# A change to a kernel

A Trainium2 kernel in Tile for eight cores. Each change is traced through the code before it is run; then its result is given, and at the end why.

## The inputs

From the reference program:

~~~python
D_MODEL = 1024
BATCH = 1
SEQ = 1024
DEPTH = 1
MIX_WIDTH = D_MODEL
CONV_WIDTH = MIX_WIDTH // 2
CONV_GROUPS = 8
CONV_K = 3
RET_WIDTH = MIX_WIDTH - CONV_WIDTH
RET_HEADS = 4
RET_HEAD_DIM = RET_WIDTH // RET_HEADS
RET_CHUNK = 128
ROPE_BASE = 10000.0
D_FF = 4 * D_MODEL
NORM_EPS = 1e-6
IN_COLS = 3 * CONV_WIDTH + 4 * RET_WIDTH
kernel_name = "hymba_conv_retention_hybrid"
_drawn_inputs = setup_float32
def setup_float32(seed: int = 0) -> dict:
    key = jax.random.key(0)
    ks = jax.random.split(key, 11)
    f32 = jnp.float32
    x = jax.random.normal(ks[0], (BATCH, SEQ, D_MODEL), f32)
    norm1_g = 1.0 + 0.05 * jax.random.normal(ks[1], (D_MODEL,), f32)
    w_in = jax.random.normal(ks[2], (D_MODEL, IN_COLS), f32) * D_MODEL ** -0.5
    conv_w = jax.random.normal(ks[3], (CONV_K, CONV_WIDTH), f32) * CONV_K ** -0.5
    conv_norm_g = 1.0 + 0.05 * jax.random.normal(ks[4], (CONV_WIDTH,), f32)
    ret_norm_g = 1.0 + 0.05 * jax.random.normal(ks[5], (RET_WIDTH,), f32)
    w_out = jax.random.normal(ks[6], (MIX_WIDTH, D_MODEL), f32) * MIX_WIDTH ** -0.5
    norm2_g = 1.0 + 0.05 * jax.random.normal(ks[7], (D_MODEL,), f32)
    w_up = jax.random.normal(ks[8], (D_MODEL, D_FF), f32) * D_MODEL ** -0.5
    w_down = jax.random.normal(ks[9], (D_FF, D_MODEL), f32) * D_FF ** -0.5
    final_norm_g = 1.0 + 0.05 * jax.random.normal(ks[10], (D_MODEL,), f32)
    return {"x": x, "norm1_g": norm1_g, "w_in": w_in, "conv_w": conv_w,
            "conv_norm_g": conv_norm_g, "ret_norm_g": ret_norm_g, "w_out": w_out,
            "norm2_g": norm2_g, "w_up": w_up, "w_down": w_down,
            "final_norm_g": final_norm_g}
def setup_float32(seed=0):
    import zlib
    import numpy as np
    out = dict(_drawn_inputs(seed))
    spreads = {}
    factors = {'ret_norm_g': 3.195, 'conv_norm_g': 2.812}
    for name, (base, spread) in spreads.items():
        noise = np.random.default_rng([zlib.crc32(name.encode()), seed]).standard_normal(out[name].shape)
        drawn = base * np.exp(spread * noise) if base else spread * noise
        out[name] = __import__('jax').numpy.asarray(drawn.astype(out[name].dtype))
    for name, factor in factors.items():
        out[name] = (out[name] * factor).astype(out[name].dtype)
    return out
def setup_inputs():
    return {k: jnp.asarray(v).astype(jnp.bfloat16) for k, v in setup_float32(0).items()}
~~~

## The kernel

This version passes the check below.

~~~python
import numpy as np
import ml_dtypes
from concourse import mybir, bass
from concourse.libnrt import PhysicalAddress, get_dma_mask_from_physical, logical_to_physical_core_id
from concourse.kernels.custom_comms.operand import DstId, remote_transfer
BF = mybir.dt.bfloat16
F32 = mybir.dt.float32
AF = mybir.ActivationFunctionType
ALU = mybir.AluOpType
ET = mybir.EngineType
EPS = 1e-6
def input_shard_spec():
    return {
        "x": (None, "hbm", None),
        "w_up": (None, "hbm"),
        "w_down": (None, "hbm"),
        "final_norm_g": ("hbm",),
    }
def _tables():
    bf = lambda a: np.ascontiguousarray(a.astype(np.float32)).astype(ml_dtypes.bfloat16)
    ident = np.eye(128)
    swap = np.zeros((128, 128))
    for j in range(128):
        swap[(j + 64) % 128, j] = 1.0
    ones = np.full((128, 128), 1.0 / 128)
    blk = np.kron(np.eye(2), np.full((64, 64), 1.0 / 64))
    cst = bf(np.concatenate([ident, swap, ones, blk], axis=1))
    inv = 1.0 / (10000.0 ** (np.arange(64) / 64.0))
    cs = np.zeros((2, 128, 1024))
    for half in range(2):
        ang = inv[:, None] * (np.arange(512) + 512 * half)[None, :]
        cs[half, :, :512] = np.concatenate([np.cos(ang)] * 2, axis=0)
        cs[half, :, 512:] = np.concatenate([-np.sin(ang), np.sin(ang)], axis=0)
    dec = np.zeros((4, 128, 640))
    zeta = np.zeros((4, 128, 5), np.float32)
    r = np.arange(512)
    for h in range(4):
        lg = np.log(1.0 - 2.0 ** (-5.0 - h))
        f = r[None, :128] - np.arange(128)[:, None]
        dec[h, :, :128] = np.where(f >= 0, np.exp(lg * np.maximum(f, 0)), 0.0) * 128 ** -0.5
        dec[h, :, 128:] = np.exp(lg * (r - 511.0))[None, :]
        zeta[h, :, :4] = (np.exp(lg * (511.0 - r)) * 128 ** -0.5).reshape(4, 128).T
        zeta[h, :, 4] = np.exp(lg * 512.0)
    every = np.concatenate([np.kron(np.ones((n, n)), np.eye(128 // n)) for n in (4, 2)], axis=1)
    return cst, bf(cs.reshape(256, 1024)), bf(dec.reshape(512, 640)), zeta.reshape(512, 5), bf(every)
def _phys(lg, arm):
    return logical_to_physical_core_id(lg, arm.node_id_4, trn_type="TRN2")
def _engines(arm, targets):
    base = arm.logical % 128 - arm.logical % 8
    me = arm.pa.phys
    phs = [_phys(base + t, arm) for t in targets]
    legal = [get_dma_mask_from_physical(me, p) for p in phs]
    per = 16 // len(targets)
    order = sorted(range(len(targets)), key=lambda i: bin(legal[i]).count("1"))
    taken, masks = 0, [0] * len(targets)
    narrow = 0
    for l in legal:
        if bin(l).count("1") < 16:
            narrow |= l
    for i in order:
        free = legal[i] & ~taken
        pick = [e for e in range(16) if free >> e & 1 and not narrow >> e & 1]
        pick += [e for e in range(16) if free >> e & 1 and narrow >> e & 1]
        if bin(legal[i]).count("1") < 16:
            pick = [e for e in range(16) if free >> e & 1]
        pick = pick[:per]
        masks[i] = sum(1 << e for e in pick)
        taken |= masks[i]
    return [(PhysicalAddress.from_phys(p), m) for p, m in zip(phs, masks)]
def _spread_engines(arm):
    me = arm.logical % 8
    base = arm.logical % 128 - me
    phs = [_phys(base + t, arm) for t in range(8)]
    legal = [get_dma_mask_from_physical(arm.pa.phys, p) for p in phs]
    far = 0xffff
    for l in legal:
        far &= l
    split = lambda m: [sum(1 << e for e in es) for es in zip(*[iter([e for e in range(16) if m >> e & 1])] * 2)]
    groups = {True: split(0xffff & ~far), False: split(far)}
    if any(len(g) != 4 for g in groups.values()):
        return _engines(arm, list(range(8)))
    masks = [groups[l == 0xffff][(t ^ me) % 4] for t, l in enumerate(legal)]
    if any(masks[a] & masks[b] for a in range(8) for b in range(a)):
        return _engines(arm, list(range(8)))
    return [(PhysicalAddress.from_phys(p), m) for p, m in zip(phs, masks)]
def _gather_masks(arm):
    base = arm.logical % 128 - arm.logical % 8
    return [get_dma_mask_from_physical(_phys(base + t, arm), _phys(base, arm)) for t in range(8)]
def _gather_parts(arm, n):
    m = _gather_masks(arm)[arm.logical % 8]
    es = [e for e in range(16) if m >> e & 1]
    return [sum(1 << e for e in es[q::n]) for q in range(n)]
def _xfer(pa, mask, sem, src, dst):
    return remote_transfer(dst_ids=[DstId(rid=pa.rid, pnc=pa.pnc)], dma_engine_mask=mask,
                           remote_sem=sem.sem, src=src, dst=dst)
def kernel(tc, ins, outs):
    nc = tc.nc
    out = outs[0][0]
    x = ins["x"][0]
    cst_np, cs_np, dec_np, zeta_np, every_np = _tables()
    cst_d = nc.inline_tensor(cst_np, name="cst_d")
    cs_d = nc.inline_tensor(cs_np, name="cs_d")
    dec_d = nc.inline_tensor(dec_np, name="dec_d")
    zeta_d = nc.inline_tensor(zeta_np, name="zeta_d")
    every_d = nc.inline_tensor(every_np, name="every_d")
    PE, ACT, DVE, POOL, SP = nc.tensor, nc.scalar, nc.vector, nc.gpsimd, nc.sync
    SYNC = mybir.DependencyInfo(mybir.DependencyClass.Sync, mybir.DependencyReason.DATA)
    with tc.sbuf_pool(name="sb", bufs=1) as sb, tc.psum_pool(name="ps", bufs=8) as ps:
        def bank(name, dt=F32, w=512):
            return ps.tile([128, w], dt, name=name, tag="b")
        flow = []
        def bulk(out_, in_, depth=3, after=()):
            d = SP.dma_start(out=out_, in_=in_)
            if len(flow) >= depth:
                tc.add_manual_dep(d.ins, flow[-depth].ins.name, SYNC, reason="pace")
            for a in after:
                tc.add_manual_dep(d.ins, a.ins.name, SYNC, reason="pace")
            flow.append(d)
            return d
        xq = [sb.tile([128, 2, 1024], BF, name=f"xq{i}", tag="big4", bufs=4) for i in range(2)]
        xt = [xq[t // 2][:, t % 2, :] for t in range(4)]
        cst = sb.tile([128, 512], BF, name="cst")
        g1v = sb.tile([8, 128], BF, name="g1v")
        ACT.dma_start(out=g1v[:], in_=ins["norm1_g"][:].rearrange("(k p) -> k p", p=128))
        for t, q in enumerate((SP, SP, ACT, SP)):
            q.dma_start(out=xt[t], in_=x[128 * t:128 * t + 128, :])
        nc.scalar.preload_act_table_set("natural_log_exp_and_others")
        ident, swap, ones, blk = (cst[:, 128 * i:128 * i + 128] for i in range(4))
        sin = sb.tile([128, 128], BF, name="sin")
        halo = sb.tile([128, 2], BF, name="halo")
        YR = sb.tile([128, 8, 128], BF, name="YR")
        YC = sb.tile([128, 8, 128], BF, name="YC")
        xr = [sb.tile([128, 512], BF, name=f"xr{s}") for s in range(2)]
        u2P = sb.tile([128, 4, 256], BF, name="u2P")
        ss2P = sb.tile([128, 5], F32, name="ss2P")
        hP = [sb.tile([128, 4, 256], BF, name=f"hP{g}") for g in range(4)]
        PARTS = ((2, 0, 0, 2, 0), (2, 0, 1, 2, 256), (4, 1, 0, 4, 512), (2, 1, 1, 2, 640), (4, 1, 2, 4, 896))
        gat = [sb.tile([128, 4 // g, 2 * g, 1 + 256 // g], F32, name=f"gat{t}") for t, (g, *_) in enumerate(PARTS)]
        warm = sb.tile([128, 512], BF, name="warm")
        DVE.memset(warm[:], 0.0)
        DVE.memset(cst[:, 0:128], 1.0)
        POOL.affine_select(out=cst[:, 0:128], in_=cst[:, 0:128], pattern=[[-1, 128]], compare_op=ALU.is_equal,
                           fill=0.0, base=0, channel_multiplier=1)
        DVE.memset(sin[:], 0.0)
        DVE.memset(halo[:], 0.0)
        eps = sb.tile([128, 1], F32, name="eps")
        DVE.memset(eps[:], EPS)
        pid = SP.partition_id()
        half = SP.snap(pid % 2, min_val=0, max_val=1)
        head = SP.snap(pid // 2, min_val=0, max_val=3)
        hc = SP.snap(head * 128, min_val=0, max_val=384)
        win = ins["w_in"][:].rearrange("(k p) c -> p k c", p=128)
        wz = {}
        wpair = {}
        def load_w(nm, j):
            if nm in "kv":
                wpair["q" if nm == "k" else "g"] = w2 = sb.tile([128, 2, 8, 128], BF, name="wz_" + nm, tag="big4", bufs=4)
                wz[nm] = w2[:, 0]
            elif nm in wpair:
                wz[nm] = wpair[nm][:, 1]
            else:
                wz[nm] = sb.tile([128, 8, 128], BF, name="wz_" + nm)[:]
            bulk(wz[nm], win[:, :, bass.ds(hc + j * 512, 128)], depth=4)
        vec = sb.tile([9, 128], BF, name="vec")
        cs = sb.tile([128, 1024], BF, name="cs")
        dec = sb.tile([128, 640], BF, name="dec")
        zeta = sb.tile([128, 5], F32, name="zeta")
        load_w("k", 4)
        load_w("q", 3)
        load_w("v", 5)
        SP.dma_start(out=cst[:, 128:512], in_=cst_d[:, 128:512])
        bulk(cs[:], cs_d[bass.ds(half * 128, 128), :], depth=4)
        SP.dma_start(out=zeta[:], in_=zeta_d[bass.ds(hc, 128), :])
        load_w("g", 6)
        bulk(dec[:], dec_d[bass.ds(hc, 128), :], depth=4)
        SP.dma_start(out=vec[0:4, :], in_=ins["norm2_g"][:].rearrange("(k p) -> k p", p=128)[bass.ds(half * 4, 4), :])
        SP.dma_start(out=vec[4:7, :], in_=ins["conv_w"][:, bass.ds(hc, 128)])
        SP.dma_start(out=vec[7:8, :], in_=ins["conv_norm_g"][:].rearrange("(a c) -> a c", a=1)[:, bass.ds(hc, 128)])
        SP.dma_start(out=vec[8:9, :], in_=ins["ret_norm_g"][:].rearrange("(a c) -> a c", a=1)[:, bass.ds(hc, 128)])
        load_w("cc", 1)
        load_w("ch", 2)
        load_w("cb", 0)
        wo = sb.tile([128, 8, 512], BF, name="wo")
        wov = ins["w_out"][:].rearrange("(k p) c -> p k c", p=128)
        for kk in (4, 0):
            bulk(wo[:, kk:kk + 4, :], wov[:, kk:kk + 4, bass.ds(half * 512, 512)], depth=2)
        gfg = {g: sb.tile([128, 512 // g], BF, name=f"gf{g}") for g in (4, 2)}
        every = sb.tile([128, 256], BF, name="every")
        with tc.collective(
            replica_groups=[list(range(8))], sems=16,
            shared_outs=[t[:] for t in (sin, halo, YR, YC, *xr, u2P, ss2P, *hP, *gat)],
        ) as cc:
            s_state, s_halo, s_yr, s_yc, s_x, s_u, s_ss = cc.sems[0:7]
            s_h, s_gat = cc.sems[7:11], cc.sems[11:16]
            def pair_send(src, dst, sem, first_only=False):
                for arm in tc.SwitchCoreId([ET.Pool], n=256):
                    me = arm.logical % 8
                    if first_only and me % 2:
                        cc.wait_inc(sem, 16, acquire=[dst])
                        continue
                    (pa, mask), = _engines(arm, [me ^ 1])
                    cc.remote_dma_fused([_xfer(pa, mask, sem, src, dst)])
                if not first_only:
                    cc.wait_inc(sem, 16, acquire=[dst])
            def spread(src, dst, sem):
                for arm in tc.SwitchCoreId([ET.Pool], n=256):
                    me = arm.logical % 8
                    cc.remote_dma_fused([
                        _xfer(pa, mask, sem, src[:, 128 * (t // 2):128 * (t // 2) + 128], dst[:, me, :])
                        for t, (pa, mask) in enumerate(_spread_engines(arm))])
                cc.wait_inc(sem, 16, acquire=[dst[:]])
            def rms_rstd(dst, ss, n, power=-0.5):
                t = sb.tile(list(ss.shape), F32, name="lnt", tag="lnt", bufs=4)
                ACT.activation(t[:], ss, AF.Ln, bias=eps[:], scale=1.0 / n)
                ACT.activation(dst, t[:], AF.Exp, scale=power)
            xT = sb.tile([128, 8, 512], BF, name="xT", tag="big8", bufs=1)
            ss1 = sb.tile([128, 4], F32, name="ss1")
            rs = sb.tile([128, 4], F32, name="rs")
            def square(t, eng):
                junk = sb.tile([128, 1024], BF, name="junk", tag="t2", bufs=4)
                if eng is ACT:
                    ACT.activation(junk[:], xt[t], AF.Square, accum_out=ss1[:, t:t + 1])
                else:
                    DVE.tensor_tensor_reduce(junk[:], xt[t], xt[t], 1.0, 0.0, ALU.mult, ALU.add, accum_out=ss1[:, t:t + 1])
            def z_rows(z, nm, c0, w):
                for k in range(8):
                    PE.matmul(z, lhsT=wz[nm][:, k, :], rhs=xT[:, k, c0:c0 + w], start=(k == 0), stop=(k == 7))
            def z_tile(nm):
                z = bank("z" + nm)
                z_rows(z[:], nm, 0, 512)
                return z
            def halves(nm, between):
                z = bank("z" + nm)
                z_rows(z[:, 0:256], nm, 0, 256)
                between()
                z_rows(z[:, 256:512], nm, 256, 256)
                return z
            def zcopy(z, nm):
                zb = sb.tile([128, 512], BF, name="zb" + nm, tag="zb", bufs=2)
                ACT.copy(zb[:], z[:])
                return zb
            def swapped(zb, nm):
                sw = bank("sw" + nm)
                PE.matmul(sw[:], lhsT=swap, rhs=zb[:], start=True, stop=True)
                return sw
            def rotate(zb, sw, nm, eng):
                a = sb.tile([128, 512], BF, name="ra" + nm)
                b = sb.tile([128, 512], BF, name="rb" + nm)
                rot = sb.tile([128, 512], BF, name="rr" + nm)
                eng.tensor_tensor(a[:], zb[:], csr[:, 0:512], ALU.mult)
                DVE.tensor_tensor(b[:], sw[:], csr[:, 512:1024], ALU.mult)
                DVE.tensor_tensor(rot[:], a[:], b[:], ALU.add)
                return rot
            def group_sq(src, nm, c0, w):
                sq = sb.tile([128, w], BF, name="sq" + nm, tag="sqg", bufs=3)
                ACT.activation(sq[:], src[:, c0:c0 + w], AF.Square)
                return sq
            def group_rstd(dst, sq, mat, nm, c0, w):
                ms = bank("ms" + nm)
                PE.matmul(ms[:, 0:w], lhsT=mat, rhs=sq[:], start=True, stop=True)
                l = sb.tile([128, w], F32, name="l" + nm, tag="lg", bufs=2)
                ACT.activation(l[:], ms[:, 0:w], AF.Ln, bias=eps[:])
                ACT.activation(dst[:, c0:c0 + w], l[:], AF.Exp, scale=-0.5)
            f32t = lambda nm: sb.tile([128, 512], F32, name=nm, tag="f", bufs=5)
            bft = lambda nm: sb.tile([128, 512], BF, name=nm)
            with tc.manual_schedule(engines={ET.PE, ET.DVE, ET.Activation}):
                wp = bank("wp")
                for i in range(5):
                    PE.matmul(wp[:], lhsT=warm[:, 0:128], rhs=warm[:], start=True, stop=True)
                square(0, ACT)
                for t in range(4):
                    n = 5
                    tp, tq = bank("tp", BF, 1024), bank("tq", BF, 1024)
                    for k in range(8):
                        PE.transpose((tp if k < n else tq)[:, 128 * k:128 * k + 128], xt[t][:, 128 * k:128 * k + 128], ident)
                    if t == 0:
                        gp = bank("gp", BF, 1024)
                        PE.transpose(gp[:, 0:8], g1v[:], cst[0:8, 0:8])
                        g1T = sb.tile([128, 8], F32, name="g1T")
                        DVE.tensor_copy(g1T[:], gp[:, 0:8])
                    tv = tp[:].rearrange("p (k r) -> p k r", k=8)
                    c = slice(128 * t, 128 * t + 128)
                    DVE.tensor_tensor(xT[:, 0:n, c], tv[:, 0:n, :], g1T[:, 0:n].rearrange("p (k a) -> p k a", a=1).broadcast_to([128, n, 128]), ALU.mult)
                    for k in range(n, 8):
                        ACT.activation(xT[:, k, c], tq[:, 128 * k:128 * k + 128], AF.Copy, scale=g1T[:, k:k + 1])
                square(1, ACT)
                square(2, DVE)
                square(3, DVE)
                rms_rstd(rs[:], ss1[:], 1024)
                rh = sb.tile([128, 4], BF, name="rh")
                rl0 = sb.tile([128, 4], BF, name="rl0")
                DVE.tensor_copy(rh[:], rs[:])
                DVE.tensor_tensor(rl0[:], rs[:], rh[:], ALU.subtract)
                zk = halves("k", lambda: None)
                zbk = zcopy(zk, "k")
                rsb = sb.tile([128, 512], F32, name="rsb")
                zq = z_tile("q")
                rbp = bank("rbp")
                for t in range(4):
                    for i, p in enumerate((rh, rl0)):
                        PE.matmul(rbp[:, 128 * t:128 * t + 128], lhsT=p[:, t:t + 1].broadcast_to([128, 128]), rhs=ident, start=(i == 0), stop=(i == 1))
                ACT.copy(rsb[:], rbp[:])
                csr = sb.tile([128, 1024], BF, name="csr", tag="t2", bufs=4)
                DVE.tensor_tensor(csr[:].rearrange("p (j r) -> p j r", j=2), cs[:].rearrange("p (j r) -> p j r", j=2),
                                  rsb[:].rearrange("p (j r) -> p j r", j=1).broadcast_to([128, 2, 512]), ALU.mult)
                zbq = zcopy(zq, "q")
                zv = bank("zv")
                for t in range(4):
                    for k in range(8):
                        PE.matmul(zv[:, 128 * t:128 * t + 128], lhsT=xT[:, k, 128 * t:128 * t + 128], rhs=wz["v"][:, k, :],
                                  start=(k == 0), stop=(k == 7))
                    if t == 1:
                        swk = swapped(zbk, "k")
                kr = rotate(zbk, swk, "k", DVE)
                swq = swapped(zbq, "q")
                qr = rotate(zbq, swq, "q", POOL)
                rsb2 = sb.tile([128, 512], F32, name="rsb2")
                POOL.tensor_tensor(rsb2[:], rsb[:], rsb[:], ALU.mult)
                v = sb.tile([128, 4, 128], BF, name="v")
                for t in range(4):
                    ACT.activation(v[:, t, :], zv[:, 128 * t:128 * t + 128], AF.Copy, scale=rs[:, t:t + 1])
                vps = bank("vps", BF, 1024)
                PE.transpose(vps[:, 0:9], vec[:], cst[0:9, 0:9])
                vt = sb.tile([128, 9], F32, name="vt")
                DVE.tensor_copy(vt[:], vps[:, 0:9])
                taps = sb.tile([128, 3, 128], BF, name="taps")
                for j in range(3):
                    ACT.activation(taps[:, j, :], ident, AF.Copy, scale=vt[:, 4 + j:5 + j])
                kz = sb.tile([128, 4, 128], BF, name="kz")
                def key_rows():
                    kt = bank("kt", BF, 1024)
                    for t in range(4):
                        PE.transpose(kt[:, 128 * t:128 * t + 128], kr[:, 128 * t:128 * t + 128], ident)
                    DVE.tensor_tensor(kz[:], kt[:, 0:512].rearrange("p (t d) -> p t d", t=4),
                                      zeta[:, 0:4].rearrange("p (t a) -> p t a", a=1).broadcast_to([128, 4, 128]), ALU.mult)
                zg = halves("g", key_rows)
                zgs, ga, ge, gl, gd = f32t("zgs"), f32t("ga"), f32t("ge"), f32t("gl"), f32t("gd")
                DVE.tensor_tensor(zgs[:], zg[:], rsb[:], ALU.mult)
                st = bank("st")
                for i in (3, 0, 1, 2):
                    for t in range(i + 1):
                        PE.matmul(st[:, 128 * i:128 * i + 128], lhsT=kz[:, t, :], rhs=v[:, t, :], start=(t == 0), stop=(t == i))
                sout = sb.tile([128, 128], BF, name="sout")
                ACT.activation(sout[:], st[:, 384:512], AF.Copy, scale=zeta[:, 4:5])
                sc_in = sb.tile([128, 3, 128], BF, name="sc_in")
                ACT.copy(sc_in[:].rearrange("p t e -> p (t e)"), st[:, 0:384])
                sc = bank("sc")
                for i in range(4):
                    PE.matmul(sc[:, 128 * i:128 * i + 128], lhsT=kr[:, 128 * i:128 * i + 128], rhs=qr[:, 128 * i:128 * i + 128], start=True, stop=True)
                sm = sb.tile([128, 4, 128], BF, name="sm")
                DVE.tensor_tensor(sm[:], sc[:].rearrange("p (t r) -> p t r", t=4),
                                  dec[:, 0:128].rearrange("p (a r) -> p a r", a=1).broadcast_to([128, 4, 128]), ALU.mult)
                qy = bft("qy")
                POOL.tensor_tensor(qy[:], qr[:], dec[:, 128:640], ALU.mult)
                pair_send(sout[:], sin[:], s_state, first_only=True)
                for arm in tc.SwitchCoreId([ET.Pool], n=256):
                    me = arm.logical % 8
                    targets = [me, me ^ 1]
                    cc.remote_dma_fused([
                        _xfer(pa, mask, s_x, xt[me // 2][:, 512 * (t % 2):512 * (t % 2) + 512], xr[me % 2][:])
                        for t, (pa, mask) in zip(targets, _engines(arm, targets))])
                cc.wait_inc(s_x, 16, acquire=[xr[0][:], xr[1][:]])
                ACT.activation(ga[:], zgs[:], AF.Abs)
                ACT.activation(ge[:], ga[:], AF.Exp, scale=-1.0)
                ACT.activation(gl[:], ge[:], AF.Ln, bias=1.0)
                zcc = z_tile("cc")
                ccb = sb.tile([128, 512], F32, name="ccb")
                DVE.tensor_tensor(ccb[:], zcc[:], rsb2[:], ALU.mult)
                DVE.scalar_tensor_tensor(gd[:], zgs[:], 0.0, gl[:], ALU.min, ALU.subtract)
                o = bank("o")
                PE.matmul(o[:], lhsT=sin[:], rhs=qy[:], start=True, stop=False)
                for i in range(4):
                    c = slice(128 * i, 128 * i + 128)
                    if i:
                        PE.matmul(o[:, c], lhsT=sc_in[:, i - 1, :], rhs=qy[:, c], start=False, stop=False)
                    PE.matmul(o[:, c], lhsT=v[:, i, :], rhs=sm[:, i, :], start=False, stop=(i == 3))
                sqr = group_sq(o, "r", 0, 512)
                gs = bft("gs")
                ACT.activation(gs[:], gd[:], AF.Exp)
                sg = bft("sg")
                rr = bft("rr")
                zch = bank("zch")
                u = sb.tile([128, 512], BF, name="u")
                uh = sb.tile([128, 2], BF, name="uh")
                z_rows(zch[:, 256:512], "ch", 256, 256)
                group_rstd(rr, sqr, ones, "r", 0, 512)
                zch2 = bank("zch2")
                z_rows(zch2[:, 0:256], "ch", 0, 256)
                DVE.tensor_tensor(u[:, 256:512], zch[:, 256:512], ccb[:, 256:512], ALU.mult)
                DVE.tensor_copy(uh[:], u[:, 510:512])
                pair_send(uh[:], halo[:], s_halo, first_only=True)
                DVE.tensor_tensor(sg[:], zgs[:], gs[:], ALU.mult)
                DVE.tensor_tensor(u[:, 0:256], zch2[:, 0:256], ccb[:, 0:256], ALU.mult)
                yr0, yr = bft("yr0"), bft("yr")
                DVE.scalar_tensor_tensor(yr0[:], o[:], vt[:, 8:9], rr[:], ALU.mult, ALU.mult)
                yr_i = DVE.tensor_tensor(yr[:], yr0[:], sg[:], ALU.mult)
                spread(yr, YR, s_yr)
                CB = ((0, 256), (256, 256))
                zcb = [bank(f"zcb{i}") for i in range(2)]
                z_rows(zcb[0][:, 0:128], "cb", 0, 128)
                cv, cvh = bank("cv"), bank("cvh")
                for j in (2, 1, 0):
                    PE.matmul(cv[:, 2:512], lhsT=taps[:, j, :], rhs=u[:, j:j + 510], start=(j == 2), stop=(j == 0))
                PE.matmul(cvh[:, 0:2], lhsT=taps[:, 2, :], rhs=u[:, 0:2], start=True, stop=False)
                PE.matmul(cvh[:, 0:2], lhsT=taps[:, 0, :], rhs=halo[:], start=False, stop=False)
                PE.matmul(cvh[:, 0:1], lhsT=taps[:, 1, :], rhs=halo[:, 1:2], start=False, stop=False)
                PE.matmul(cvh[:, 1:2], lhsT=taps[:, 1, :], rhs=u[:, 0:1], start=False, stop=True)
                cr = sb.tile([128, 512], F32, name="cr")
                DVE.tensor_tensor(cr[:, 2:512], cv[:, 2:512], rsb[:, 2:512], ALU.mult)
                DVE.tensor_tensor(cr[:, 0:2], cvh[:, 0:2], rsb[:, 0:2], ALU.mult)
                z_rows(zcb[0][:, 128:256], "cb", 128, 128)
                z_rows(zcb[1][:, 0:256], "cb", 256, 256)
                po = [bank(f"po{i}") for i in range(4)]
                pc = lambda c: po[c][:, 0:256]
                def residual(c):
                    for q in range(2):
                        PE.matmul(pc(c)[:, 128 * q:128 * q + 128], lhsT=xr[q][:, 128 * c:128 * c + 128], rhs=ident, start=(q == 0), stop=False)
                def out_ret(c):
                    for h in range(4):
                        PE.matmul(pc(c), lhsT=wo[:, 4 + h, 128 * c:128 * c + 128], rhs=YR[:, 2 * h:2 * h + 2, :], start=False, stop=False)
                yc0, rc, yc = bft("yc0"), bft("rc"), bft("yc")
                for i, (c0, w) in enumerate(CB):
                    DVE.tensor_tensor(yc0[:, c0:c0 + w], zcb[i][:, 0:w], cr[:, c0:c0 + w], ALU.mult)
                    sq = sb.tile([128, w], BF, name=f"sqc{i}")
                    DVE.tensor_tensor(sq[:], yc0[:, c0:c0 + w], yc0[:, c0:c0 + w], ALU.mult)
                    group_rstd(rc, sq, blk, f"c{i}", c0, w)
                    if i == 0:
                        for c in range(4):
                            residual(c)
                for c0, w in CB:
                    yc_i = DVE.scalar_tensor_tensor(yc[:, c0:c0 + w], yc0[:, c0:c0 + w], vt[:, 7:8], rc[:, c0:c0 + w], ALU.mult, ALU.mult)
                spread(yc, YC, s_yc)
                for c in range(4):
                    out_ret(c)
                hb = sb.tile([128, 4, 256], BF, name="hb")
                u2 = sb.tile([128, 4, 256], BF, name="u2")
                for c in range(4):
                    for h in range(4):
                        PE.matmul(pc(c), lhsT=wo[:, h, 128 * c:128 * c + 128], rhs=YC[:, 2 * h:2 * h + 2, :], start=False, stop=(h == 3))
                    DVE.tensor_scalar(u2[:, c, :], pc(c), vt[:, c:c + 1], None, ALU.mult)
                    ACT.copy(hb[:, c, :], pc(c))
            wu = [sb.tile([128, 8, 512], BF, name=f"wu{g}", tag="big8" if g == 3 else f"wu{g}", bufs=1) for g in range(4)]
            wuv = ins["w_up"][:].rearrange("(k p) c -> p k c", p=128)
            wdv = ins["w_down"][:].rearrange("(f p) c -> p f c", p=128)
            wd = [sb.tile([128, 4, 512], BF, name=f"wd{i}", tag="big4" if i >= 4 else f"wd{i}", bufs=4 if i >= 4 else 1) for i in range(8)]
            def load_up(g, own, after=()):
                if own:
                    bulk(wu[g][:, 0:4, :], wuv[:, bass.ds(half * 4, 4), 512 * g:512 * g + 512], depth=2, after=after)
                else:
                    bulk(wu[g][:, 4:8, :], wuv[:, bass.ds(4 - half * 4, 4), 512 * g:512 * g + 512], depth=2, after=after)
            def load_down(i, after=()):
                off = half * 16 + 4 * i if i < 4 else 16 - half * 16 + 4 * (i - 4)
                bulk(wd[i][:], wdv[:, bass.ds(off, 4), :], depth=2, after=after)
            load_up(0, True)
            load_up(1, True)
            load_up(0, False, after=(yc_i,))
            load_up(1, False)
            load_up(2, True)
            load_up(2, False)
            load_up(3, True)
            load_up(3, False)
            for i in range(8):
                load_down(i)
            for g, t in gfg.items():
                n, w = 128 // g, 512 // g
                for q in range(g):
                    SP.dma_start(out=t[n * q:n * q + n, :], in_=ins["final_norm_g"][w * q:w * q + w].rearrange("(a c) -> a c", a=1).broadcast_to([n, w]))
            SP.dma_start(out=every[:], in_=every_d[:, :])
            pair_send(u2[:], u2P[:], s_u)
            hO = [sb.tile([128, 4, 256], BF, name=f"hO{g}", tag="t2", bufs=4) for g in range(4)]
            pu = {}
            def up(b, ks):
                if b not in pu:
                    pu[b] = bank("pu")
                for j in range(2):
                    f = 256 * (b % 2) + 128 * j
                    for k in ks:
                        PE.matmul(pu[b][:, 256 * j:256 * j + 256], lhsT=wu[b // 2][:, k, f:f + 128],
                                  rhs=(u2 if k < 4 else u2P)[:, k % 4, :], start=(k == 0 and j == 0), stop=(k == 7 and j == 1))
            def relu2(b):
                rl = sb.tile([128, 512], BF, name="rl", tag="rl", bufs=3)
                ACT.activation(rl[:], pu[b][:], AF.Relu)
                j = 2 * (b % 2)
                DVE.tensor_tensor(hO[b // 2][:, j:j + 2, :].rearrange("p j r -> p (j r)"), rl[:], rl[:], ALU.mult)
                if b % 2:
                    pair_send(hO[b // 2][:], hP[b // 2][:], s_h[b // 2])
            for b in range(4):
                up(b, range(4))
            hq = [bank(f"hq{s}") for s in range(2)]
            for g, s, r0, dr, c0 in PARTS:
                n = 128 // g
                for c in range(4):
                    q, o1 = c * g // 4, c0 - 512 * s + 128 * (c % (4 // g))
                    PE.matmul(hq[s][n * q:n * q + n, o1:o1 + 128], lhsT=hb[:, c, 128 * s + r0:128 * s + 128:dr], rhs=ident,
                              start=True, stop=True, tile_position=(0, n * q))
            for b in range(4):
                up(b, range(4, 8))
                relu2(b)
            hres = sb.tile([128, 1024], BF, name="hres")
            for s in range(2):
                DVE.tensor_copy(hres[:, 512 * s:512 * s + 512], hq[s][:])
            ss2 = sb.tile([128, 5], F32, name="ss2")
            junk2 = sb.tile([128, 1024], BF, name="junk2")
            for t, (g, _, _, _, c0) in enumerate(PARTS):
                c1 = c0 + 512 // g
                ACT.activation(junk2[:, c0:c1], hres[:, c0:c1], AF.Square, accum_out=ss2[:, t:t + 1])
            pair_send(ss2[:], ss2P[:], s_ss)
            tot2 = sb.tile([128, 5], F32, name="tot2")
            DVE.tensor_tensor(tot2[:], ss2[:], ss2P[:], ALU.add)
            th, tl = sb.tile([128, 5], BF, name="th"), sb.tile([128, 5], BF, name="tl")
            DVE.tensor_copy(th[:], tot2[:])
            DVE.tensor_tensor(tl[:], tot2[:], th[:], ALU.subtract)
            r2 = sb.tile([128, 10], F32, name="r2")
            for b in range(4, 8):
                up(b, range(8))
                relu2(b)
            fin = [ET.Pool, ET.SP, ET.Activation, ET.DVE]
            hs = [*hO, *hP]
            def rows(pd, fo, w, r2s, h, g):
                hf = sb.tile([128, w], F32, name="hf", tag=f"hf{w}", bufs=2)
                DVE.scalar_tensor_tensor(hf[:], pd, r2s, h, ALU.mult, ALU.add)
                junk3 = sb.tile([128, 512], BF, name="junk3", tag="junk", bufs=2)
                ACT.activation(junk3[:, 0:w], hf[:], AF.Square, accum_out=fo[:, 0:1])
                DVE.tensor_tensor(fo[:, 1:1 + w // 2].bitcast(BF), hf[:], g, ALU.mult)
            pds = {}
            def down(t, fs):
                g, s, r0, dr, _ = PARTS[t]
                n, w = 128 // g, 512 // g
                if t not in pds:
                    pds[t] = bank("pd")
                for f in fs:
                    for j in range(4):
                        for q in range(g):
                            PE.matmul(pds[t][n * q:n * q + n, 0:w], lhsT=hs[f][:, j, 128 * s + r0:128 * s + 128:dr], rhs=wd[f][:, j, w * q:w * q + w],
                                      start=(f == 0 and j == 0), stop=(f == 7 and j == 3), tile_position=(0, n * q))
            def collect(t):
                g, _, _, _, c0 = PARTS[t]
                n, w = 128 // g, 512 // g
                fo = sb.tile([128, 1 + w // 2], F32, name=f"fo{t}")
                i = t if g == 4 else 5 + t
                rows(pds[t][:, 0:w], fo, w, r2[:, i:i + 1], hres[:, c0:c0 + w], gfg[g][:])
                for arm in tc.SwitchCoreId([ET.Pool], n=256):
                    me = arm.logical % 8
                    p, m = me // 2, me % 2
                    pa = PhysicalAddress.from_phys(_phys(arm.logical % 128 - me, arm))
                    p0 = n * (p % g)
                    cc.remote_dma_fused([
                        _xfer(pa, mask, s_gat[t], fo[n * q:n * q + n, :], gat[t][p0:p0 + n, p // g, g * m + q, :])
                        for q, mask in enumerate(_gather_parts(arm, g))])
            def stats(t):
                g = PARTS[t][0]
                cc.wait_inc(s_gat[t], gat_count, acquire=[gat[t][:]])
                tt = sb.tile([128, 4 // g], F32, name=f"tt{t}")
                DVE.tensor_reduce(tt[:], gat[t][:, :, :, 0], mybir.AxisListType.X, ALU.add)
                rt = sb.tile([128, 4 // g], F32, name=f"rt{t}")
                rms_rstd(rt[:], tt[:], 1024)
                return rt
            def store(t, b, rt):
                g, s, r0, dr, _ = PARTS[t]
                w = 512 // g
                ft = sb.tile([128, 2 * g, w], BF, name="ft", tag="f", bufs=5)
                DVE.tensor_scalar(ft[:], gat[t][:, b, :, 1:1 + w // 2].bitcast(BF), rt[:, b:b + 1], None, ALU.mult)
                row = 512 * s + 256 * b + r0
                SP.dma_start(out=out[row:row + 128 * dr - dr + 1:dr, :], in_=ft[:].rearrange("p s c -> p (s c)"))
            def finish(*ts):
                nonlocal gat_count
                for arm in tc.SwitchCoreId(fin, n=256):
                    if arm.logical % 8:
                        continue
                    gat_count = sum(bin(m).count("1") for m in _gather_masks(arm))
                    rt = stats(ts[0])
                    store(ts[0], 0, rt)
                    if len(ts) > 1:
                        rl = stats(ts[1])
                    if PARTS[ts[0]][0] == 2:
                        store(ts[0], 1, rt)
                    if len(ts) > 1:
                        store(ts[1], 0, rl)
            gat_count = 0
            with tc.manual_schedule(engines={ET.PE, ET.DVE, ET.Activation, ET.SP, ET.Pool}):
                tm = bank("tm")
                for i in range(2):
                    for j, t in enumerate((th, tl)):
                        PE.matmul(tm[:, 5 * i:5 * i + 5], lhsT=every[:, 128 * i:128 * i + 128], rhs=t[:], start=(j == 0), stop=(j == 1))
                rms_rstd(r2[:], tm[:, 0:10], 1024, power=-1.0)
                down(0, range(4))
                down(1, range(4))
                down(0, range(4, 8))
                collect(0)
                down(1, range(4, 8))
                collect(1)
                finish(0)
                down(2, range(8))
                collect(2)
                finish(1)
                down(3, range(8))
                finish(2)
                collect(3)
                down(4, range(8))
                collect(4)
                finish(3, 4)
~~~

## The check

Each version is built for the chip and then run in the instruction-level simulator with its race detector on. The run must end, and the outputs must be finite and agree with the reference within bounds. A version can fail by a data race, a semaphore race, a deadlock, NaN or inf, wrong values, a read of memory that it has not written, or a refusal by the build. The simulator fills memory that was never written with NaN and refuses most reads of bytes that still belong to an earlier tile. Tile gives a tile its slot at its first write; tiles of one tag take their slots in the order in which the code first writes them, while other ready work may be reordered; a deadlock over slots is found when the kernel is built. The race detector takes semaphore waits and drains, with what follows from them, as order. Queue order serves between TensorE's matmuls and transposes, except in the row-tile case below; on another engine it does not order a compute instruction's write after an earlier compute instruction's read, whatever the distance. It also counts as data races, when nothing orders them, two engines on one PSUM bank and 32-partition quadrant, reads included; two matmuls from different row tiles of one tiling mode into one bank and quadrant; and two Pool instructions in which different Q7 cores both read or both write the same 16 partitions, the cores being counted from each operand's start partition. A wait on an engine's compute instruction covers its earlier compute instructions. Most reads of SBUF or PSUM bytes last written under another tensor's name are refused, padding included.

## Change 1, to the kernel above

~~~diff
--- before.py
+++ after.py
@@ -106,6 +106,8 @@
     PE, ACT, DVE, POOL, SP = nc.tensor, nc.scalar, nc.vector, nc.gpsimd, nc.sync
     SYNC = mybir.DependencyInfo(mybir.DependencyClass.Sync, mybir.DependencyReason.DATA)
     with tc.sbuf_pool(name="sb", bufs=1) as sb, tc.psum_pool(name="ps", bufs=8) as ps:
+        def part_rows(s, r0, dr, n):
+            return slice(128 * s + r0, 128 * s + r0 + dr * (n - 1) + 1, dr)
         def bank(name, dt=F32, w=512):
             return ps.tile([128, w], dt, name=name, tag="b")
         flow = []
@@ -129,12 +131,12 @@
         sin = sb.tile([128, 128], BF, name="sin")
         halo = sb.tile([128, 2], BF, name="halo")
         YR = sb.tile([128, 8, 128], BF, name="YR")
-        YC = sb.tile([128, 8, 128], BF, name="YC")
+        YC = [sb.tile([128, 8, 64], BF, name=f"YC{i}") for i in range(2)]
         xr = [sb.tile([128, 512], BF, name=f"xr{s}") for s in range(2)]
         u2P = sb.tile([128, 4, 256], BF, name="u2P")
         ss2P = sb.tile([128, 5], F32, name="ss2P")
         hP = [sb.tile([128, 4, 256], BF, name=f"hP{g}") for g in range(4)]
-        PARTS = ((2, 0, 0, 2, 0), (2, 0, 1, 2, 256), (4, 1, 0, 4, 512), (2, 1, 1, 2, 640), (4, 1, 2, 4, 896))
+        PARTS = ((2, 0, 0, 1, 0), (2, 0, 64, 1, 256), (4, 1, 64, 2, 512), (2, 1, 0, 1, 640), (4, 1, 65, 2, 896))
         gat = [sb.tile([128, 4 // g, 2 * g, 1 + 256 // g], F32, name=f"gat{t}") for t, (g, *_) in enumerate(PARTS)]
         warm = sb.tile([128, 512], BF, name="warm")
         DVE.memset(warm[:], 0.0)
@@ -182,16 +184,15 @@
         load_w("cb", 0)
         wo = sb.tile([128, 8, 512], BF, name="wo")
         wov = ins["w_out"][:].rearrange("(k p) c -> p k c", p=128)
-        for kk in (4, 0):
-            bulk(wo[:, kk:kk + 4, :], wov[:, kk:kk + 4, bass.ds(half * 512, 512)], depth=2)
+        bulk(wo[:, 4:8, :], wov[:, 4:8, bass.ds(half * 512, 512)], depth=2)
         gfg = {g: sb.tile([128, 512 // g], BF, name=f"gf{g}") for g in (4, 2)}
         every = sb.tile([128, 256], BF, name="every")
         with tc.collective(
-            replica_groups=[list(range(8))], sems=16,
-            shared_outs=[t[:] for t in (sin, halo, YR, YC, *xr, u2P, ss2P, *hP, *gat)],
+            replica_groups=[list(range(8))], sems=17,
+            shared_outs=[t[:] for t in (sin, halo, YR, *YC, *xr, u2P, ss2P, *hP, *gat)],
         ) as cc:
-            s_state, s_halo, s_yr, s_yc, s_x, s_u, s_ss = cc.sems[0:7]
-            s_h, s_gat = cc.sems[7:11], cc.sems[11:16]
+            s_state, s_halo, s_yr, s_x, s_u, s_ss = cc.sems[0:6]
+            s_yc, s_h, s_gat = cc.sems[6:8], cc.sems[8:12], cc.sems[12:17]
             def pair_send(src, dst, sem, first_only=False):
                 for arm in tc.SwitchCoreId([ET.Pool], n=256):
                     me = arm.logical % 8
@@ -203,10 +204,11 @@
                 if not first_only:
                     cc.wait_inc(sem, 16, acquire=[dst])
             def spread(src, dst, sem):
+                w = dst.shape[2]
                 for arm in tc.SwitchCoreId([ET.Pool], n=256):
                     me = arm.logical % 8
                     cc.remote_dma_fused([
-                        _xfer(pa, mask, sem, src[:, 128 * (t // 2):128 * (t // 2) + 128], dst[:, me, :])
+                        _xfer(pa, mask, sem, src[:, w * (t // 2):w * (t // 2) + w], dst[:, me, :])
                         for t, (pa, mask) in enumerate(_spread_engines(arm))])
                 cc.wait_inc(sem, 16, acquire=[dst[:]])
             def rms_rstd(dst, ss, n, power=-0.5):
@@ -343,7 +345,8 @@
                 sout = sb.tile([128, 128], BF, name="sout")
                 ACT.activation(sout[:], st[:, 384:512], AF.Copy, scale=zeta[:, 4:5])
                 sc_in = sb.tile([128, 3, 128], BF, name="sc_in")
-                ACT.copy(sc_in[:].rearrange("p t e -> p (t e)"), st[:, 0:384])
+                sc_i = ACT.copy(sc_in[:].rearrange("p t e -> p (t e)"), st[:, 0:384])
+                bulk(wo[:, 0:4, :], wov[:, 0:4, bass.ds(half * 512, 512)], depth=2, after=(sc_i,))
                 sc = bank("sc")
                 for i in range(4):
                     PE.matmul(sc[:, 128 * i:128 * i + 128], lhsT=kr[:, 128 * i:128 * i + 128], rhs=qr[:, 128 * i:128 * i + 128], start=True, stop=True)
@@ -355,10 +358,12 @@
                 pair_send(sout[:], sin[:], s_state, first_only=True)
                 for arm in tc.SwitchCoreId([ET.Pool], n=256):
                     me = arm.logical % 8
-                    targets = [me, me ^ 1]
+                    p = me // 2
+                    parts = [(t, a) for t in (me, me ^ 1) for a in range(2)]
                     cc.remote_dma_fused([
-                        _xfer(pa, mask, s_x, xt[me // 2][:, 512 * (t % 2):512 * (t % 2) + 512], xr[me % 2][:])
-                        for t, (pa, mask) in zip(targets, _engines(arm, targets))])
+                        _xfer(pa, mask, s_x, xt[p // 2 + 2 * a][64 * (p % 2):64 * (p % 2) + 64, 512 * (t % 2):512 * (t % 2) + 512],
+                              xr[me % 2][64 * a:64 * a + 64, :])
+                        for (t, a), (pa, mask) in zip(parts, _engines(arm, [t for t, _ in parts]))])
                 cc.wait_inc(s_x, 16, acquire=[xr[0][:], xr[1][:]])
                 ACT.activation(ga[:], zgs[:], AF.Abs)
                 ACT.activation(ge[:], ga[:], AF.Exp, scale=-1.0)
@@ -393,8 +398,9 @@
                 DVE.tensor_tensor(u[:, 0:256], zch2[:, 0:256], ccb[:, 0:256], ALU.mult)
                 yr0, yr = bft("yr0"), bft("yr")
                 DVE.scalar_tensor_tensor(yr0[:], o[:], vt[:, 8:9], rr[:], ALU.mult, ALU.mult)
-                yr_i = DVE.tensor_tensor(yr[:], yr0[:], sg[:], ALU.mult)
-                spread(yr, YR, s_yr)
+                byp = lambda a: a[:].rearrange("e (a p r) -> e a p r", a=2, p=4)
+                yr_i = DVE.tensor_tensor(yr[:].rearrange("e (p a r) -> e a p r", a=2, p=4), byp(yr0), byp(sg), ALU.mult)
+                spread(yr[:], YR, s_yr)
                 CB = ((0, 256), (256, 256))
                 zcb = [bank(f"zcb{i}") for i in range(2)]
                 z_rows(zcb[0][:, 0:128], "cb", 0, 128)
@@ -427,18 +433,27 @@
                     if i == 0:
                         for c in range(4):
                             residual(c)
-                for c0, w in CB:
+                for i, (c0, w) in enumerate(CB):
                     yc_i = DVE.scalar_tensor_tensor(yc[:, c0:c0 + w], yc0[:, c0:c0 + w], vt[:, 7:8], rc[:, c0:c0 + w], ALU.mult, ALU.mult)
-                spread(yc, YC, s_yc)
+                    spread(yc[:, c0:c0 + w], YC[i], s_yc[i])
                 for c in range(4):
                     out_ret(c)
                 hb = sb.tile([128, 4, 256], BF, name="hb")
                 u2 = sb.tile([128, 4, 256], BF, name="u2")
+                for i in range(2):
+                    for c in range(4):
+                        for h in range(4):
+                            PE.matmul(pc(c).rearrange("e (m r) -> e m r", m=2)[:, :, 64 * i:64 * i + 64], lhsT=wo[:, h, 128 * c:128 * c + 128],
+                                      rhs=YC[i][:, 2 * h:2 * h + 2, :], start=False, stop=(i == 1 and h == 3))
+                        if i and c % 2 == 0:
+                            DVE.tensor_scalar(u2[:, c, :], pc(c), vt[:, c:c + 1], None, ALU.mult)
+                        elif i:
+                            ACT.activation(u2[:, c, :], pc(c), AF.Copy, scale=vt[:, c:c + 1])
                 for c in range(4):
-                    for h in range(4):
-                        PE.matmul(pc(c), lhsT=wo[:, h, 128 * c:128 * c + 128], rhs=YC[:, 2 * h:2 * h + 2, :], start=False, stop=(h == 3))
-                    DVE.tensor_scalar(u2[:, c, :], pc(c), vt[:, c:c + 1], None, ALU.mult)
-                    ACT.copy(hb[:, c, :], pc(c))
+                    if c % 2 == 0:
+                        ACT.copy(hb[:, c, :], pc(c))
+                    else:
+                        DVE.tensor_copy(hb[:, c, :], pc(c))
             wu = [sb.tile([128, 8, 512], BF, name=f"wu{g}", tag="big8" if g == 3 else f"wu{g}", bufs=1) for g in range(4)]
             wuv = ins["w_up"][:].rearrange("(k p) c -> p k c", p=128)
             wdv = ins["w_down"][:].rearrange("(f p) c -> p f c", p=128)
@@ -453,8 +468,8 @@
                 bulk(wd[i][:], wdv[:, bass.ds(off, 4), :], depth=2, after=after)
             load_up(0, True)
             load_up(1, True)
-            load_up(0, False, after=(yc_i,))
-            load_up(1, False)
+            load_up(0, False, after=(yr_i,))
+            load_up(1, False, after=(yc_i,))
             load_up(2, True)
             load_up(2, False)
             load_up(3, True)
@@ -491,7 +506,7 @@
                 n = 128 // g
                 for c in range(4):
                     q, o1 = c * g // 4, c0 - 512 * s + 128 * (c % (4 // g))
-                    PE.matmul(hq[s][n * q:n * q + n, o1:o1 + 128], lhsT=hb[:, c, 128 * s + r0:128 * s + 128:dr], rhs=ident,
+                    PE.matmul(hq[s][n * q:n * q + n, o1:o1 + 128], lhsT=hb[:, c, part_rows(s, r0, dr, n)], rhs=ident,
                               start=True, stop=True, tile_position=(0, n * q))
             for b in range(4):
                 up(b, range(4, 8))
@@ -531,7 +546,7 @@
                 for f in fs:
                     for j in range(4):
                         for q in range(g):
-                            PE.matmul(pds[t][n * q:n * q + n, 0:w], lhsT=hs[f][:, j, 128 * s + r0:128 * s + 128:dr], rhs=wd[f][:, j, w * q:w * q + w],
+                            PE.matmul(pds[t][n * q:n * q + n, 0:w], lhsT=hs[f][:, j, part_rows(s, r0, dr, n)], rhs=wd[f][:, j, w * q:w * q + w],
                                       start=(f == 0 and j == 0), stop=(f == 7 and j == 3), tile_position=(0, n * q))
             def collect(t):
                 g, _, _, _, c0 = PARTS[t]
@@ -558,10 +573,12 @@
             def store(t, b, rt):
                 g, s, r0, dr, _ = PARTS[t]
                 w = 512 // g
-                ft = sb.tile([128, 2 * g, w], BF, name="ft", tag="f", bufs=5)
-                DVE.tensor_scalar(ft[:], gat[t][:, b, :, 1:1 + w // 2].bitcast(BF), rt[:, b:b + 1], None, ALU.mult)
-                row = 512 * s + 256 * b + r0
-                SP.dma_start(out=out[row:row + 128 * dr - dr + 1:dr, :], in_=ft[:].rearrange("p s c -> p (s c)"))
+                ft = sb.tile([128, 2 * g, w], BF, name="ft", tag="ft", bufs=6)
+                row = 512 * s + 256 * (r0 // 64) + r0 % 64 + 128 * b
+                cuts = (0, g, 2 * g) if t == len(PARTS) - 1 else (0, 2 * g)
+                for q, s0, s1 in zip((SP, ACT), cuts, cuts[1:]):
+                    DVE.tensor_scalar(ft[:, s0:s1], gat[t][:, b, s0:s1, 1:1 + w // 2].bitcast(BF), rt[:, b:b + 1], None, ALU.mult)
+                    q.dma_start(out=out[row:row + 127 * dr + 1:dr, w * s0:w * s1], in_=ft[:, s0:s1].rearrange("p s c -> p (s c)"))
             def finish(*ts):
                 nonlocal gat_count
                 for arm in tc.SwitchCoreId(fin, n=256):
~~~

### Trace

**Step 1. The hunks.**
- `part_rows` is new: a strided row slice for `hb` and `hs`.
- `YC` becomes two [128,8,64] tiles. `PARTS` gets new `r0`/`dr`.
- The load of `wo[:, 0:4]` moves later, behind `sc_i`.
- `sems` goes 16→17, with the slices renumbered.
- `spread` takes its width from `dst.shape[2]`.
- The `s_x` exchange sends four 64-row pieces.
- `yr` is written in permuted column order.
- `yc` is sent in two spreads on `s_yc[0]` and `s_yc[1]`.
- The `YC` matmuls write strided columns of `po`. `u2` and `hb` alternate between DVE and ACT.
- The `after` of two `load_up` calls changes.
- `hq` and `down` use `part_rows`.
- `ft` moves to tag "ft" with 6 slots. The store rows change, and the last store is split over SP and ACT.

**Step 2. Semaphore slices.** `cc.sems[0:6]` unpacks into six names. Then [6:8] is two, [8:12] four and [12:17] five, so 17 in all. No index is used twice.

**Step 3. Which rows does a core own now?** The input view "(a p r)" of `yr0` puts column 256a+64p+r at output position 128p+64a+r. `spread` with w=128 sends core t columns 128(t//2) onwards, so core p holds, in `YR[:, 2h+m]`, local column 64a+r = row 512m+256a+64p+r.

For `yc`, `spread(yc[:, c0:c0+w], YC[i], s_yc[i])` has w=64 and starts at 64p inside chunk 256i. `YC[i][:, 2h+m, r]` is row 512m+256i+64p+r. The matmul writes `[:, :, 64*i:64*i + 64]` of "(m r)", that is column 128m+64i+r. The two agree.

**Step 4. Residual.** The source is `xt[p // 2 + 2 * a][64 * (p % 2):...]`. For p=0, a=0 it is tile 0, row 0. For p=1, a=1 it is tile 2, rows 64..127 = 320..383 = 256+64. For p=3, a=1 it is tile 3, rows 64..127 = 448..511 = 256+192. The destination is partitions 64a..64a+63, so local row 64a+r, the same map.

Does `wait_inc(s_x, 16)` still fit? `_engines` gets four targets, per = 4, and `taken` keeps the masks apart. Each core receives two pieces from itself and two from its peer: 4 × 4 = 16. The acquire lists both `xr` tiles, and each is covered in both 64-row halves.

**Step 5. Permuted DVE write.** Output strides are a:64, p:128, r:1, which needs three free dims. The Trainium skill lists the two-tensor layout as three 3-D patterns, and takes partitions from dim 0 apart from the step/count pairs, so three free dims fit. Both inputs start at partition 0 in SBUF.

**Step 6. Two spreads.** Spread 0 reads `yc[:, 0:256]` while DVE writes columns 256..511: disjoint bytes. Each spread delivers 8 × 2 = 16 increments to its own semaphore, so spread 1 cannot satisfy spread 0's wait. Every core sends before it waits, and the second send does not need a peer's second, so no cycle forms. `YC[i]` is filled by all eight senders, then acquired by `acquire=[dst[:]]`.

**Step 7. PSUM accumulation.** `residual` starts with q=0, clearing the bank's bits; q=1 overwrites its columns; `out_ret` and both `YC` passes add. No matmul that writes the columns of i=0 carries a stop. Is that a fault? Not on the chip: the Trainium skill's PSUM page says the stop flag has no observable effect on hardware, and a start clears the bank's bits. No later start falls in these banks before `u2` and `hb` are read.

Bank order of tag "b" is unchanged: `zcb0`, `cv`, `cvh`, `zcb1`, `msc0`, `po0..3`, `msc1`. `po` now frees after the later `hb` copies, none of which needs a new bank.

DVE and ACT both read each `po[c]`. For c=0 DVE writes `u2`, ACT later copies `hb`; for c=1 the reverse. They touch one bank within one tile, and such pairs are serialised by the bank tracking. `ACT.activation(..., AF.Copy, scale=vt[:, c:c + 1])` has a legal fp32 per-partition scale, and norm2 columns 0..3 of `vt` are the right ones.

**Step 8. Moved `wo` load.** It waits on `sc_i`, which needs `kz`, `v` and `zeta`, whose loads are already earlier in `flow`. `wo[:, 0:4]` is read first in the `YC` matmuls, a tracked dependency. `load_up(1, True)` paces on this load, and `sc_i` does not depend on it. `yr_i` and `yc_i` exist before use.

**Step 9. Parts and output rows.**
- t=0: columns 0..63; t=1: 64..127; t=3: 128..191.
- t=2: 192,194..254; t=4: 193..255, slice stop 128+65+62+1 = 256.

All 256 columns are covered once, with n=64 or 32 rows, so the matmul shapes hold.

In `gat`, partition P means p = bg + P//n. For g=2: row 512s+256a+64(2b+P//64)+P%64 = 512s+256a+128b+P, and the code's `row` plus P gives the same. For g=4, t=2: 768+64(P//32)+2(P%32) = 768+2P, as coded. For t=4 it starts at 769 and stops at 769+254+1 = 1024. Rows 0..1023 are written once each. `tot2`, `every` and `r2` index by partition within a part, so the row relabelling does not reach them.

**Step 10. Split store.** cuts are (0,4,8): DVE writes `ft[:, 0:4]`, SP stores columns 0..511, DVE writes `ft[:, 4:8]`, ACT stores 512..1023. Activation is in `fin`. Bytes of the two halves differ.

**Step 11. Space.** `ft` adds 6 × 2048 = 12288 B. Summing, padded to 32 B:
- big4 16384; constants and shared tiles through `eps` 35584; `wz` singles 6144; vec/cs/dec/zeta 3616; `wo` 8192; gf and `every` 1280: 71200.
- lnt 256, big8 8192, ss1/rs 64, t2 8192, zb 2048, rotation 6144, sqg 3072, lg 4096, f 10240, bft 9216: 122720.
- the remaining named tiles of the scheduled block 19392: 142112.
- wu0–2 24576, wd0–3 16384, rl 3072, hres 2048, ss2 to r2 2240, hf 3072, junk 2048, fo 2208, tt/rt 320: 198080.

With ft it is 210368 B. The skill's usable size is about 208 KiB, leaving about 2,500 B. It fits by this count, narrowly; any small builder constants are not shown. Eight stores use six slots, and the seventh waits only for an earlier store's DMA.

**Step 12. Weighing.** Row maps, counts and orders all close. The riskiest new access is the split `YC` accumulate, closed by `[:, :, 64 * i:64 * i + 64]` matching `w * (t // 2)`. The remaining doubt is the SBUF slack of about 2,500 B, a possible refusal. The forecast is that the version passes.

Verdict before the run: it passes the check (chance of passing: 83 in 100).

### Result

The version passed the check.

## Why change 1 passed

A near version read memory that it had not written, or went out of bounds:

~~~text
concourse.bass_interp.WorkerFailure: Worker process crashed during simulation: 1 (exit code 1), 3 (exit code 1), 4 (exit code 1), 5 (exit code 1), 6 (exit code 1), 7 (exit code 1), 8 (exit code 1)
Worker 1 raised RuntimeError: Attempt to read data for sbuf tensor wo_162 (id: 39) accessed memory that's uninitialized
(The other workers' errors are in this exception's `raised`, and on stderr.)
~~~

From that version to this one:

~~~diff
--- before.py
+++ after.py
@@ -347,4 +347,5 @@
                 sc_in = sb.tile([128, 3, 128], BF, name="sc_in")
                 sc_i = ACT.copy(sc_in[:].rearrange("p t e -> p (t e)"), st[:, 0:384])
+                bulk(wo[:, 0:4, :], wov[:, 0:4, bass.ds(half * 512, 512)], depth=2, after=(sc_i,))
                 sc = bank("sc")
                 for i in range(4):
@@ -466,5 +467,4 @@
                 off = half * 16 + 4 * i if i < 4 else 16 - half * 16 + 4 * (i - 4)
                 bulk(wd[i][:], wdv[:, bass.ds(off, 4), :], depth=2, after=after)
-            bulk(wo[:, 0:4, :], wov[:, 0:4, bass.ds(half * 512, 512)], depth=2, after=(sc_i,))
             load_up(0, True)
             load_up(1, True)
~~~

The easiest break was the delayed load of `wo[:, 0:4, :]`. Tile derives read-after-write order from the order in which the code issues accesses, so a read issued before the write has no writer to wait for.

Here `bulk(wo[:, 0:4, :], ..., after=(sc_i,))` stands directly after `sc_i`, well before the first matmuls with `lhsT=wo[:, h, 128 * c:128 * c + 128]`. Those matmuls therefore wait for the load. `out_ret` reads only `wo[:, 4 + h, ...]`, loaded earlier. The kernel before the change loaded both halves ahead of the collective.

The near version had the same load just before `load_up(0, True)`, after those matmuls in the code. Its message, "sbuf tensor wo_162 ... uninitialized", fits: `wo[:, 0:4]` had no earlier writer. The message names the tensor but not the instruction; the reader is likely the first of those `YC` matmuls. `after=(sc_i,)` cannot repair that, because it only delays the DMA and holds no reader. The rule comes from Tile's access tracking; the message supports it. Behaviour on a chip was not run.

The trace in hindsight. Step 8 decided it: "`wo[:, 0:4]` is read first in the `YC` matmuls, a tracked dependency". It leaves unsaid that tracking helps only because the `bulk` call precedes those reads in the code, the point on which the near version failed. One detail in Step 8 is false: the `zeta` load is not in `flow`, because it is a plain `SP.dma_start` and only `bulk` appends there; it still stands earlier in the code, so the conclusion holds. Step 4's count of 16 rests on masks from `get_dma_mask_from_physical`, whose body is not printed. Step 7's "bank tracking" closure and Step 11's narrow SBUF slack were left open to builder behaviour; the pass settles that the build accepts the space and that the detector finds no bank conflict.

To carry over. When a weight load is moved later in a Tile kernel, check that its call still stands before the first read of those bytes in code order; an added dependency on the load does not make an earlier reader wait.
